# Transformer trunk: compressed attention, convolution, dense FFN and mixture-of-experts FFN

A Trainium2 kernel in Tile, and a series of changes to it. Each change is traced through the code, then its result is given.

The kernel walks `DEPTH` layers, each an attention and convolution phase followed by a dense FFN on even layers or eight experts on odd ones. `Stream` loads weights by DMA into nine `raw` slots and splits all but the `CMP_L` items into high and low F32R tiles in four `wh` and four `wl` slots, and `mm3` joins the parts with three matmuls into PSUM. In the expert layer, one-hot matrices gather 128 token slots per expert, seven chunks of 512 hidden columns are run, and `combine` adds the scaled results back into `xt`. Small jobs wait in the Python lists `beside`, `spread` and `side`, and `moe_in` and `run_side` pop them between matmuls. The framework derives waits and slot reuse from tile accesses, and a final dynamic loop handles experts with more than 128 tokens.

## The inputs

The reference program's inputs, by name, type and shape:

~~~text
x: float32 [1, 256, 1024]
positions: int32 [1, 256]
attn_norm_g: float32 [2, 1024]
ffn_norm_g: float32 [2, 1024]
w_in: float32 [2, 1024, 2328]
w_out: float32 [2, 1024, 1024]
q_norm_g: float32 [2, 64]
k_norm_g: float32 [2, 3, 64]
cmp_pos_k: float32 [2, 32, 64]
cmp_w1_k: float32 [2, 2048, 128]
cmp_w2_k: float32 [2, 128, 64]
cmp_pos_v: float32 [2, 32, 64]
cmp_w1_v: float32 [2, 2048, 128]
cmp_w2_v: float32 [2, 128, 64]
conv_w: float32 [2, 31, 512]
conv_b: float32 [2, 512]
conv_ln_g: float32 [2, 512]
conv_ln_b: float32 [2, 512]
ffn_w_gate: float32 [1, 1024, 3584]
ffn_w_up: float32 [1, 1024, 3584]
ffn_w_down: float32 [1, 3584, 1024]
moe_router: float32 [1, 1024, 8]
moe_w_gate: float32 [1, 8, 1024, 3584]
moe_w_up: float32 [1, 8, 1024, 3584]
moe_w_down: float32 [1, 8, 3584, 1024]
~~~

## The kernel

This version passes the check below. Parts that the changes do not touch are left out, as marked.

~~~python
import math
from contextlib import ExitStack
import numpy as np
import concourse.bass as bass
import concourse.tile as tile
from concourse import mybir
from concourse.bass import ds
from concourse._compat import with_exitstack
F32 = mybir.dt.float32
F32R = mybir.dt.float32r
I32 = mybir.dt.int32
BF16 = mybir.dt.bfloat16
AF = mybir.ActivationFunctionType
ALU = mybir.AluOpType
AX = mybir.AxisListType
PSUM = bass.MemoryType.PSUM
P = 128
D = 1024
S = 256
NB = 2
DK = 8
HEADS = 8
KV = 2
G = 4
HD = 64
NCMP = 15
CMP_LEN = 32
CONV_K = 31
FF = 3584
NE = 8
EPS = 1e-6
BIG = 1e30
HUGE = 3e38
INV_FREQ = (np.float32(500000.0) ** (np.float32(-2.0) * np.arange(8, dtype=np.float32)
                                     / np.float32(16.0))).astype(np.float32)
TWO_PI_HI = 6.28125
TWO_PI_MID = 1.93500518798828125e-3
TWO_PI_LO = 3.0199159819e-7
MAGIC = 12582912.0
TINY = 1.1754943508222875e-38
RAW = 9
WB = 4
CMP_L = 16
NDT = (17, 16)
SEQ = """
# ... lines 46 to 54 left out
BOUNDS = {("attn", 0): "ooooozyoomxohahmhmqhmhuhhth", ("ffn", 0): "oooozyooooaxmhhqhmhuhmhhht",
          ("attn", 1): "ooooozsrooxoamltqk"}
T2 = 8
def sub_ap(t, offset, ap):
    return bass.AP(tensor=t.tensor, offset=t.offset + offset, ap=ap)
@with_exitstack
def trunk(ctx: ExitStack, tc: tile.TileContext, x, positions, attn_norm_g, ffn_norm_g, w_in, w_out,
# ... lines 62 to 65 left out
    DEPTH = w_in.shape[0]
    const = ctx.enter_context(tc.tile_pool(name="const", bufs=1))
    par = ctx.enter_context(tc.tile_pool(name="par", bufs=1))
    rawp = ctx.enter_context(tc.tile_pool(name="rawp", bufs=RAW))
    wp = ctx.enter_context(tc.tile_pool(name="wp", bufs=WB))
    keep = ctx.enter_context(tc.tile_pool(name="keep", bufs=1))
    act2 = ctx.enter_context(tc.tile_pool(name="act2", bufs=2))
    nsm = ctx.enter_context(tc.tile_pool(name="nsm", bufs=2))
    pa = ctx.enter_context(tc.tile_pool(name="pa", bufs=2, space=PSUM))
    pb = ctx.enter_context(tc.tile_pool(name="pb", bufs=2, space=PSUM))
    pacc = ctx.enter_context(tc.tile_pool(name="pacc", bufs=2, space=PSUM))
    manual = ExitStack()
    manual.enter_context(tc.manual_schedule())
    def bank_a(name="ma"):
        return pa.tile([P, 512], F32, name=name, tag="ma")
    def bank_b(name="mb"):
        return pb.tile([P, 512], F32, name=name, tag="mb")
    def acc_bank(name="acc"):
        return pacc.tile([P, 2, 512], F32, name=name, tag="acc")
    def w_rows(w, k0, nk, c0, ncol):
        return w[k0 * P:(k0 + nk) * P, c0:c0 + ncol].rearrange("(k p) c -> p k c", p=P)
    def in_items(layer):
        w = w_in[layer]
        its = [(w_rows(w, 0, DK, 512, 256), DK, 256)]
        def conv_in(pair):
            return [(w_rows(w, 0, DK, 1304 + part * 512 + pair * 256, 256), DK, 256) for part in range(2)]
        def rows(c0):
            return [(w_rows(w, kk * 4, 4, c0, 512), 4, 512) for kk in range(2)]
# ... lines 94 to 105 left out
    def down_items(wd, fc):
        return [(w_rows(wd, fc * 4 + kk * 2, 2, 0, D), 2, D) for kk in range(2)]
    def down_first(layer, left, fc):
        return layer % 2 == 1 and left == 0 and fc == 6
    items = []
    for layer in range(DEPTH):
        items += in_items(layer)
        i = layer // 2
        if layer % 2 == 0:
            sets = [(ffn_w_gate[i], ffn_w_up[i], ffn_w_down[i])]
        else:
            sets = [(moe_w_gate[i, e], moe_w_up[i, e], moe_w_down[i, e]) for e in range(NE)]
        prev = None
        for e, ws in enumerate(sets):
            for fc in range(7):
                down = down_items(*prev) if prev else []
                mix = mix_items(*ws, fc)
                items += down + mix if down_first(layer, len(sets) - 1 - e, fc) else mix + down
                prev = ws[2], fc
        items += down_items(*prev)
    class Stream:
        def __init__(self):
            self.raws, self.parts, self.loaded, self.freed, self.split = {}, [], 0, 0, 0
            self.order = [[n for n, it in enumerate(items) if it[1] != CMP_L], [n for n, it in enumerate(items) if it[1] == CMP_L]]
        def load(self):
            while self.loaded < len(items) and self.loaded - self.freed < RAW:
                src, na, nn = items[self.loaded]
                r = rawp.tile([P, 2048], F32, name="raw").rearrange("p (a n) -> p a n", a=na)
                if na == CMP_L:
                    for half in range(2):
                        nc.sync.dma_start(r[half * 64:half * 64 + 64], src[half])
                else:
                    nc.sync.dma_start(r, src)
                self.raws[self.loaded] = r
                self.loaded += 1
        def free(self, n):
            del self.raws[n]
            self.freed += 1
        def whole(self):
            n = self.order[1].pop(0)
            return n, self.raws[n]
        def convert(self, upto):
            while self.split < min(upto, 2 * len(self.order[0])):
                ri, half = divmod(self.split, 2)
                ri = self.order[0][ri]
                if half == 0:
                    self.load()
                _, na, nn = items[ri]
                per = na // 2
                r = self.raws[ri][:, half * per:(half + 1) * per]
                h = wp.tile([P, per, nn], F32R, name="wh", tag="wh")
                lo = wp.tile([P, per, nn], F32R, name="wl", tag="wl")
# ... lines 158 to 163 left out
        def take(self, ahead=WB):
            if not self.parts:
                self.convert(self.split + 1)
            g, h, lo = self.parts.pop(0)
            self.convert(g + ahead)
            return h, lo
        def more(self, n=1):
            self.convert(self.split + n)
        def take_group(self, n):
            return [self.take(WB - j) for j in range(n)]
    stream = Stream()
    side = []
    def run_side(n=1):
        for _ in range(min(n, len(side))):
            side.pop(0)()
    xt = keep.tile([P, NB, D], F32, name="xt")
    nc.sync.dma_start(xt[:, 0], x[0, :P])
    def bcast_row(name, src_ap, off, n, eng, tag=None):
        t = par.tile([P, n], F32, name=name, tag=tag or name)
        eng.dma_start(t, sub_ap(src_ap, off, [[0, P], [1, n]]))
        return t
    pos_i = const.tile([P, NB], I32, name="pos_i")
    nc.scalar.dma_start(pos_i, positions.rearrange("o (b p) -> p (o b)", p=P))
    posc_i = const.tile([NCMP, 1], I32, name="posc_i")
# ... lines 188 to 192 left out
    jp = const.tile([P, P], F32, name="jp")
    nc.gpsimd.iota(jp, pattern=[[1, P]], base=0, channel_multiplier=-1,
                   allow_small_or_imprecise_dtypes=True)
    iot = const.tile([P, P], F32, name="iot")
    nc.gpsimd.iota(iot, pattern=[[1, P]], base=0, channel_multiplier=0,
                   allow_small_or_imprecise_dtypes=True)
    cend = const.tile([P, NB, 16], F32, name="cend")
    nc.gpsimd.iota(cend, pattern=[[-P, NB], [16, 16]], base=31, channel_multiplier=-1,
                   allow_small_or_imprecise_dtypes=True)
    hq = const.tile([P, HEADS], F32, name="hq")
    nc.gpsimd.iota(hq, pattern=[[-16, HEADS]], base=0, channel_multiplier=1,
                   allow_small_or_imprecise_dtypes=True)
    ltm = const.tile([P, NE, NE], F32, name="ltm")
    nc.gpsimd.iota(ltm, pattern=[[1, NE], [-1, NE]], base=0, channel_multiplier=0,
                   allow_small_or_imprecise_dtypes=True)
    nhalf = const.tile([P, 2 * HEADS], F32, name="nhalf")
    nc.vector.memset(nhalf, -0.5)
    ones = const.tile([P, P], F32, name="ones")
    nc.vector.memset(ones, 1.0)
    ident = const.tile([P, P], F32, name="ident")
    nc.vector.tensor_scalar(ident, jp, 0.0, None, op0=ALU.is_equal)
    upper = const.tile([P, P], F32, name="upper")
    nc.vector.tensor_scalar(upper, jp, 0.0, None, op0=ALU.is_gt)
    def rsqrt_mean(dst, ss, n):
        w = ss.shape[-1]
        p = ss.shape[0]
        nc.vector.tensor_scalar(dst, ss, 1.0 / n, EPS, op0=ALU.mult, op1=ALU.add)
        nc.gpsimd.tensor_tensor(dst, dst, nhalf[:p, :w], op=ALU.pow)
    def evac_split(hi, lo, src):
        nc.scalar.copy(hi, src)
        nc.vector.tensor_tensor(lo, src, hi.bitcast(F32), op=ALU.subtract)
    def mm3(dst, ah, al, bh, bl, start, stop, skip=False):
        nc.tensor.matmul(dst, ah, bh, start=start, stop=False, skip_group_check=skip)
        nc.tensor.matmul(dst, ah, bl, start=False, stop=False, skip_group_check=skip)
        nc.tensor.matmul(dst, al, bh, start=False, stop=stop, skip_group_check=skip)
    def pad_to(pool, n):
        t = pool.tile([P, n // 4], F32, name="pad", bufs=1)
        nc.gpsimd.memset(t[:, :1], 0.0)
    def act_pair(name):
        h = act2.tile([P, DK, S], F32R, name=name + "H", tag="actH")
        lo = act2.tile([P, DK, S], F32R, name=name + "L", tag="actL")
        return h, lo
    def transpose_split(src, hi, lo, bank):
        pt = bank("pt").rearrange("p (k t) -> p k t", k=4)
        for k in range(4):
            nc.tensor.transpose(pt[:, k], src[:, k * P:(k + 1) * P], ident)
        evac_split(hi, lo, pt)
    class Norm:
        def __init__(self, g, hi, lo, res=None):
            self.g, self.hi, self.lo, self.res = g, hi, lo, res
            self.ss = nsm.tile([P, NB, 2], F32, name="ss")
            self.rs = nsm.tile([P, NB], F32, name="rs")
            self.xn = {}
        def add(self, b):
            for n in range(2):
                ns = slice(n * 512, (n + 1) * 512)
                nc.vector.tensor_tensor(xt[:, b, ns], xt[:, b, ns], self.res[b][:, n], op=ALU.add)
        def square(self, b):
            for n in range(2):
                junk = nsm.tile([P, 512], BF16, name="junk", bufs=1)
# ... lines 253 to 256 left out
            rsqrt_mean(rs, rs, D)
        def scale(self, b):
            if self.res:
                self.add(b)
            self.square(b)
        def mul(self, b):
            t = self.xn[b] = nsm.tile([P, D], F32, name="xn")
            for n in range(2):
                ns = slice(n * 512, (n + 1) * 512)
                nc.vector.scalar_tensor_tensor(t[:, ns], xt[:, b, ns], self.rs[:, b:b + 1], self.g[:, ns],
                                               op0=ALU.mult, op1=ALU.mult)
        def tr(self, b, banks):
            t = self.xn.get(b, xt[:, b])
            for n in range(2):
                ks, bs = slice(n * 4, n * 4 + 4), slice(b * P, (b + 1) * P)
                transpose_split(t[:, n * 512:(n + 1) * 512], self.hi[:, ks, bs], self.lo[:, ks, bs],
                                banks[n])
        def turn(self, b, banks):
            self.mul(b)
            self.tr(b, banks)
    def boundary(key, nrm, tails, heads, banks, **more):
        ops = dict(o=lambda: tails.pop(0)(), h=lambda: heads.pop(0)(), m=stream.more,
                   z=lambda: nrm.scale(0), y=lambda: nrm.mul(0), x=lambda: nrm.tr(0, banks),
# ... lines 280 to 284 left out
    later = {}
    def load_params(layer, alloc, eng):
        n = str(layer)
        qg[layer] = qg0 if layer == 0 else bcast_row("qg", q_norm_g, layer * HD, HD, eng)
        crow[layer] = alloc([34, 512], "crow" + n)
        eng.dma_start(crow[layer][0:31], conv_w[layer])
        for i, t in enumerate((conv_b, conv_ln_g, conv_ln_b)):
            eng.dma_start(crow[layer][31 + i:32 + i], t[layer][None, :])
        wgt[layer] = alloc([P, DK, 24], "wgt" + n)
        eng.dma_start(wgt[layer], w_rows(w_in[layer], 0, DK, 1280, 24))
        posr[layer] = alloc([32, 2, 2, HD], "posr" + n)
        for i, t in enumerate((cmp_pos_k, cmp_pos_v)):
            eng.dma_start(posr[layer][:, i], sub_ap(t, layer * CMP_LEN * HD, [[HD, CMP_LEN], [0, 2], [1, HD]]))
        kg[layer] = bcast_row("kg" + n, k_norm_g, layer * 3 * HD, 3 * HD, eng, tag="kg").rearrange(
            "p (s d) -> p s d", s=3)
    def load_w2(layer):
        w2[layer] = par.tile([P, 2, HD], F32, name="w2" + str(layer), tag="w2")
        for i, t in enumerate((cmp_w2_k, cmp_w2_v)):
            nc.sync.dma_start(w2[layer][:, i], t[layer])
    invf = const.tile([P, 8], F32, name="invf")
    for j in range(8):
        nc.vector.memset(invf[:, j:j + 1], float(INV_FREQ[j]))
    def rope_angles(name, n, cols, posi):
        posf = const.tile([n, cols], F32, name=name + "f")
        nc.vector.tensor_copy(posf, posi)
        ang = const.tile([n, cols, 8], F32, name=name + "a")
        for c in range(cols):
            nc.vector.tensor_scalar(ang[:, c], invf[:n], posf[:, c:c + 1], None, op0=ALU.mult)
        k = const.tile([n, cols, 8], F32, name=name + "k")
        nc.vector.tensor_scalar(k, ang, 1.0 / (2.0 * math.pi), MAGIC, op0=ALU.mult, op1=ALU.add)
        nc.vector.tensor_scalar(k, k, MAGIC, None, op0=ALU.subtract)
        for c in (TWO_PI_HI, TWO_PI_MID, TWO_PI_LO):
            nc.vector.scalar_tensor_tensor(ang, k, -c, ang, op0=ALU.mult, op1=ALU.add)
        lim = math.pi * (1.0 - 1e-7)
        nc.vector.tensor_scalar(ang, ang, lim, -lim, op0=ALU.min, op1=ALU.max)
        ca = const.tile([n, cols, 8], F32, name=name + "c")
        nc.vector.scalar_tensor_tensor(ca, ang, -1.0, ang, op0=ALU.mult, op1=ALU.max)
        nc.vector.tensor_scalar(ca, ca, -1.0, math.pi / 2.0, op0=ALU.mult, op1=ALU.add)
        later[name] = n, cols, name, ca, ang
    def rope_tables():
        def table(n, cols, name, ca, ang):
            cs = const.tile([n, cols, 2, 8], F32, name=name + "cs")
            sn = const.tile([n, cols, 2, 8], F32, name=name + "sn")
            nc.scalar.activation(cs[:, :, 0], ca, AF.Sin)
            nc.scalar.activation(sn[:, :, 1], ang, AF.Sin)
            nc.vector.tensor_copy(cs[:, :, 1], cs[:, :, 0])
            nc.vector.tensor_scalar(sn[:, :, 0], sn[:, :, 1], -1.0, None, op0=ALU.mult)
            return cs, sn
        for k in ("tok", "cmp"):
            later[k] = table(*later[k])
    def setup_masks():
        cmask = const.tile([P, P], F32R, name="cmask")
        nc.vector.tensor_scalar(cmask, upper, BIG, None, op0=ALU.mult)
        later["identR"] = const.tile([P, P], F32R, name="identR")
        nc.vector.tensor_copy(later["identR"], ident)
        swapm = const.tile([P, P], F32, name="swapm")
        nc.vector.tensor_tensor(swapm, jp, jp, op=ALU.mult)
        nc.vector.tensor_scalar(swapm, swapm, 4096.0, None, op0=ALU.is_equal)
        cmpm = const.tile([P, NB, 16], F32, name="cmpm")
        nc.vector.tensor_scalar(cmpm, cend, 0.0, BIG, op0=ALU.is_gt, op1=ALU.mult)
        nc.vector.memset(cmpm[:, :, NCMP:], BIG)
        cvalid = const.tile([P, NB], F32, name="cvalid")
        nc.vector.tensor_scalar(cvalid, cend[:, :, 0], 0.0, None, op0=ALU.is_le)
        hm = const.tile([P, HEADS], F32, name="hm")
        hm2 = const.tile([P, HEADS], F32, name="hm2")
        nc.vector.tensor_scalar(hm, hq, 0.0, None, op0=ALU.is_ge)
        nc.vector.tensor_scalar(hm2, hq, 16.0, None, op0=ALU.is_lt)
        nc.vector.tensor_tensor(hm, hm, hm2, op=ALU.mult)
        nc.vector.tensor_scalar(ltm, ltm, 0.0, None, op0=ALU.is_gt)
        later.update(cmask=cmask, swapm=swapm, cmpm=cmpm, cvalid=cvalid, hm=hm)
    def setup_q(layer):
        nc.vector.tensor_scalar(qg[layer], qg[layer], -0.125, None, op0=ALU.mult)
    def setup_layer(layer):
        n = str(layer)
        cw[layer] = par.tile([P, 4, 34], F32, name="cw" + n, tag="cw")
        cw5[layer] = par.tile([P, 4, 34], F32, name="cw5" + n, tag="cw5")
# ... lines 361 to 365 left out
        wgH[layer] = par.tile([P, DK, 24], F32R, name="wgH" + n, tag="wgH")
        wgL[layer] = par.tile([P, DK, 24], F32R, name="wgL" + n, tag="wgL")
        evac_split(wgH[layer], wgL[layer], wgt[layer])
        posT[layer] = par.tile([P, 2, 16], F32, name="posT" + n, tag="posT")
# ... lines 370 to 376 left out
    def rope(sm, v, cs, sn):
        n, h = v.shape[0], v.shape[1]
        t1 = sm.tile([P, HEADS, 16], F32, name="rope1", bufs=1)[:n, :h]
        t2 = sm.tile([P, HEADS, 16], F32, name="rope2", bufs=1)[:n, :h]
# ... lines 381 to 387 left out
    for layer in range(DEPTH):
        phase = ExitStack()
        act = phase.enter_context(tc.tile_pool(name="attn", bufs=1))
        sm = phase.enter_context(tc.tile_pool(name="attn_sm", bufs=2))
        def t2k(shape, name, dtype=F32):
            return sm.tile(shape, dtype, name=name, tag="t2k", bufs=T2)
        if layer == 0:
            nrm = Norm(gb0, *act_pair("hT"))
        else:
            nrm = Norm(gb, *act_pair("hT"), prev[0])
        hT, hTL = nrm.hi, nrm.lo
        def token_mm(dst, w, b, k):
            mm3(dst, hT[:, k, b * P:(b + 1) * P], hTL[:, k, b * P:(b + 1) * P], w[0], w[1], k == 0, k == DK - 1)
        if layer == 0:
            rope_angles("tok", P, NB, pos_i)
            nrm.scale(0)
            nrm.scale(1)
            load_params(0, t2k, nc.gpsimd)
            nrm.mul(0)
            stream.more()
            nrm.tr(0, (bank_a, bank_a))
            nrm.mul(1)
            stream.more()
        pq = [bank_b("pq") for _ in range(NB)]
        ws = []
        def q_head(k):
            ws.append(stream.take(0))
            if layer == 0 and k == 1:
                nrm.tr(1, (bank_a, bank_a))
                stream.more(2)
                rope_angles("cmp", NCMP, 1, posc_i)
            token_mm(pq[0], ws[k], 0, k)
        q_heads = [lambda k=k: q_head(k) for k in range(DK)]
        if layer == 0:
            for f in q_heads:
                f()
        else:
            boundary(("ffn", layer - 1), nrm, prev[1], q_heads, (bank_a, bank_a))
        if layer == 0:
            rope_tables()
            setup_q(0)
            setup_masks()
        for k in range(DK):
            token_mm(pq[1], ws[k], 1, k)
        cos_t, sin_t = later["tok"]
        cos_c, sin_c = later["cmp"]
        qT = act2.tile([P, HEADS, S], F32R, name="qT", tag="actH")
        qss = [sm.tile([P, HEADS], F32, name="qss") for _ in range(NB)]
        qn, qst = {}, {}
        def q_square(b):
            sq = t2k([P, HEADS, HD], "qsq")
            nc.scalar.activation(sq.rearrange("p h d -> p (h d)"), pq[b], AF.Square)
            nc.vector.tensor_reduce(qss[b], sq, AX.X, ALU.add)
            rsqrt_mean(qss[b], qss[b], HD)
        def q_rope(b):
            qn[b] = t2k([P, HEADS, HD], "qn")
            nc.vector.tensor_tensor(qn[b], pq[b].rearrange("p (h d) -> p h d", h=HEADS),
                                    qg[layer][:, None, :].to_broadcast([P, HEADS, HD]), op=ALU.mult)
            rope(sm, qn[b], cos_t[:, b], sin_t[:, b])
        def q_split(b):
            for half in range(2):
                hs = slice(half * G, half * G + G)
                v = qn[b][:, hs]
                nc.vector.tensor_tensor(v, v, qss[b][:, hs, None].to_broadcast([P, G, HD]), op=ALU.mult)
                t = qst[b, half] = t2k([P, G, 2, HD], "qst", F32R)
                nc.scalar.copy(t[:, :, 0], v)
            for half in range(2):
# ... lines 455 to 463 left out
        pus = {}
        def conv_proj(pair, n):
            part, k = divmod(n, DK)
            if n == 0:
# ... lines 468 to 476 left out
        hpad = act.tile([P, 4, S + CONV_K - 1], F32, name="hpad")
        nc.gpsimd.memset(hpad[:, :, :CONV_K - 1], 0.0)
        cv = nsm.tile([P, D], F32, name="cv", tag="xn").rearrange("p (c t) -> p c t", c=4)
        cvg = nsm.tile([P, D], F32, name="cvg", tag="xn").rearrange("p (c t) -> p c t", c=4)
        def glu(pair, pu):
            for c in range(2):
                th = t2k([P, S], "th")
# ... lines 484 to 500 left out
        def conv_enter():
            pcv["t"] = acc_bank("pcv").rearrange("p a (c t) -> p (a c) t", c=2)
        def conv_leave():
            pcv["both"], pcv["t"] = pcv["t"], None
        def tap_g(c, j, first):
# ... lines 506 to 508 left out
            else:
                tap = sm.tile([P, S], F32, name="tap", bufs=3)
# ... lines 511 to 530 left out
        def kv_proj(k):
            w = stream.take()
            for b in range(NB):
                token_mm(pk[b], w, b, k)
        kss = [sm.tile([P, 4], F32, name="kss") for _ in range(NB)]
        kT = act2.tile([P, 2, 2, KV, S], F32R, name="kT", tag="actL")
        v_sb = act.tile([P, NB, 2, P], F32, name="v_sb")
# ... lines 538 to 562 left out
        rsum = [sm.tile([P, HEADS, 3], F32, name="rsum") for _ in range(NB)]
# ... lines 564 to 567 left out
        def scores(i):
# ... lines 569 to 572 left out
            nm = sm.tile([P, hs, 2], F32, name="nm", bufs=4)
# ... lines 574 to 599 left out
        blk = act.tile([P, 2, 16, 32], F32, name="blk", tag="a4")
        gate = act.tile([P, NB, 24], F32, name="gate")
        gates = [gate[:, b].rearrange("p (h r) -> p h r", r=3) for b in range(NB)]
        def cmp_proj_out():
            kvc = kvg["kvc"] = t2k([P, 2, S], "kvc")
            nc.scalar.copy(kvc, kvg["p"][:, 0])
        def cmp_swap():
            nc.tensor.matmul(kvg["p"][:, 1], later["swapm"], kvg["kvc"], start=True, stop=True)
# ... lines 608 to 616 left out
        def gate_tanh():
            gT = kvg["gT"] = sm.tile([24, S], F32, name="gT", tag="row", bufs=1)
            nc.scalar.activation(gT, kvg["g"][:24, :S], AF.Tanh, scale=0.5)
# ... lines 620 to 627 left out
        kcT = act.tile([P, KV, 2, 16], F32R, name="kcT")
        vblk = act.tile([P, HEADS, HD], F32, name="vblk")
# ... lines 630 to 641 left out
        def cmp_gelu():
            ph = cmp_t["ph"]
            hx = sm.tile([P, 2, 32], F32, name="hx", bufs=1)
            nc.vector.tensor_copy(hx[:, :, :31], ph[:, :, :31])
            xg = sm.tile([P, 2, 30], F32, name="cg", bufs=1)
            for i in range(2):
                nc.vector.tensor_scalar(xg[:, i], hx[:, i, :30], hx[:, i, 30:31], None, op0=ALU.add)
            x3 = sm.tile([P, 2, 30], F32, name="cg3", bufs=1)
# ... lines 650 to 654 left out
            hr = sm.tile([P, KV, G, 16], F32, name="hr", bufs=1)
# ... lines 656 to 659 left out
        def cmp_heads():
# ... lines 661 to 667 left out
            kc = sm.tile([16, KV, HD], F32, name="kc", bufs=1)
# ... lines 669 to 671 left out
            sq = sm.tile([NCMP, KV, HD], F32, name="kcsq", tag="kcd", bufs=1)
            nc.vector.tensor_tensor(sq, kc[:NCMP], kc[:NCMP], op=ALU.mult)
            ss = sm.tile([NCMP, KV], F32, name="kcss")
            nc.vector.tensor_reduce(ss, sq, AX.X, ALU.add)
            rsqrt_mean(ss, ss, HD)
            vr = sm.tile([P, HD], F32, name="vr", tag="hx", bufs=1)
# ... lines 678 to 681 left out
        def cmp_norm():
# ... lines 683 to 687 left out
            kcd = cmp_t["kcd"] = sm.tile([16, KV, 2, HD], F32, name="kcd", bufs=1)
# ... lines 689 to 717 left out
        def cmp_scores(b):
# ... lines 719 to 721 left out
            sc = sm.tile([P, HEADS, 16], F32, name="scmp")
            nc.vector.tensor_tensor(sc, psc[:, :, 0], later["cmpm"][:, b][:, None, :].to_broadcast([P, HEADS, 16]), op=ALU.add)
            nc.vector.tensor_tensor(sc, psc[:, :, 1], sc, op=ALU.add)
            mn = sm.tile([P, HEADS], F32, name="mncmp")
            nc.vector.tensor_reduce(mn, sc, AX.X, ALU.min)
            nc.vector.tensor_tensor(sc, sc, mn[:, :, None].to_broadcast([P, HEADS, 16]), op=ALU.subtract)
            pcm = sm.tile([P, HEADS, 16], F32, name="pcmp")
            nc.scalar.activation(pcm, sc, AF.Exp, scale=-1.0)
            cst[b] = pcm
        def cmp_probs(b):
# ... lines 732 to 734 left out
            pcT = sm.tile([P, P], F32, name="pcT")
            nc.scalar.copy(pcT, ptc[:, :P])
            nc.vector.tensor_reduce(rsum[b][:, :, 0], pcm, AX.X, ALU.add)
            cfc = sm.tile([P, HEADS], F32, name="cfc")
# ... lines 739 to 742 left out
        def cmp_values(b):
            pcT, cfc = cst.pop(b)
            poc = bank_b("poc")
            nc.tensor.matmul(poc, pcT, vblk.rearrange("p h d -> p (h d)"), start=True, stop=True)
            o2 = t2k([P, HEADS, HD], "o2")
            nc.vector.tensor_tensor(o2, poc.rearrange("p (h d) -> p h d", h=HEADS),
                                    cfc[:, :, None].to_broadcast([P, HEADS, HD]), op=ALU.mult)
            nc.vector.tensor_tensor(ob[b], ob[b], o2, op=ALU.add)
        def join(b):
            cf = sm.tile([P, HEADS, 2], F32, name="cf")
            nc.vector.tensor_scalar(cf, rsum[b][:, :, 1:], TINY, None, op0=ALU.max)
            nc.vector.reciprocal(cf, cf)
            nc.vector.tensor_tensor(cf, cf, gates[b][:, :, 1:], op=ALU.mult)
            ob[b] = t2k([P, HEADS, HD], "o")
            for s in range(2):
                o = t2k([P, HEADS, HD], "o2") if s else ob[b]
                nc.vector.tensor_tensor(o, pos[b][:, s].rearrange("p (h d) -> p h d", h=HEADS),
                                        cf[:, :, s:s + 1].to_broadcast([P, HEADS, HD]), op=ALU.mult)
                if s:
                    nc.vector.tensor_tensor(ob[b], ob[b], o, op=ALU.add)
        def turn(b):
            bs = slice(b * P, (b + 1) * P)
            transpose_split(ob[b].rearrange("p h d -> p (h d)"), mix[:, 0:4, bs], mixL[:, 0:4, bs], bank_b)
        ln = {}
        def ln_merge(pair):
            c = slice(2 * pair, 2 * pair + 2)
            assert not vs[pair] and not gs[pair]
            src = cv[:, c] if pair else pcv["both"][:, c]
            nc.vector.tensor_tensor(cv[:, c], src, cvg[:, c], op=ALU.add)
        def ln_mean():
            pm = bank_b("pmean")
            for c in range(4):
                nc.tensor.matmul(pm[:, :S], ones, cv[:, c], start=(c == 0), stop=(c == 3))
            sqv = act.tile([P, 4, S], F32, name="sqv", tag="a4")
            for c in range(0, 4, 2):
                nc.vector.scalar_tensor_tensor(cv[:, c:c + 2], pm[:, None, :S].to_broadcast([P, 2, S]), -1.0 / 512,
                                               cv[:, c:c + 2], op0=ALU.mult, op1=ALU.add)
                nc.scalar.activation(sqv[:, c:c + 2], cv[:, c:c + 2], AF.Square)
            ln["sq"] = sqv
        def ln_var():
# ... lines 783 to 787 left out
            rv = sm.tile([P, NB], F32, name="rv")
# ... lines 789 to 867 left out
        act = phase.enter_context(tc.tile_pool(name="mixer", bufs=1))
        mx2 = phase.enter_context(tc.tile_pool(name="mixer2", bufs=2))
        sm = phase.enter_context(tc.tile_pool(name="mixer_sm", bufs=2))
        i = layer // 2
        nrm = Norm(None if layer % 2 else gf, *act_pair("hF"), pout)
        hT, hTL = nrm.hi, nrm.lo
        if layer % 2:
            hH = act.tile([P, NB, D], F32R, name="hH")
            hL = act.tile([P, NB, D], F32R, name="hL")
            lgT = act.tile([16, S], F32, name="lgT")
# ... lines 878 to 884 left out
        def split_hi(b):
            nc.scalar.copy(hH[:, b], xt[:, b])
        def split_lo(b, eng):
            eng.tensor_tensor(hL[:, b], xt[:, b], hH[:, b].bitcast(F32), op=ALU.subtract)
        hid = {}
        if layer % 2 == 0:
            pad_to(act, 384)
            gb = bcast_row("gb", attn_norm_g, (layer + 1) * D, D, nc.sync, tag="g")
            pd = [acc_bank("pd") for _ in range(NB)]
            load_params(layer + 1, lambda shape, name: act.tile(shape, F32, name=name), nc.sync)
            gk = act.tile([DK, P], F32, name="gk")
            nc.sync.dma_start(gk, ffn_norm_g[layer + 1].rearrange("(k p) -> k p", p=P))
            rt = act.tile([P, DK, NE], F32, name="rt")
            nc.sync.dma_start(rt, moe_router[0].rearrange("(k p) e -> p k e", p=P))
            def params_in():
# ... lines 900 to 903 left out
                gT = later["gT"] = par.tile([P, DK], F32, name="gT")
                nc.vector.tensor_copy(gT, pg[:, :DK])
                nc.vector.tensor_tensor(rt, rt, gT[:, :, None].to_broadcast([P, DK, NE]), op=ALU.mult)
                rt2 = later["rt2"] = par.tile([P, DK, 2 * NE], F32R, name="rt2")
                evac_split(rt2[:, :, :NE], rt2[:, :, NE:], rt)
                two = later["two"] = par.tile([16, NE], F32, name="two")
                nc.vector.tensor_scalar(two, jp[:16, :NE], -float(NE), None, op0=ALU.is_equal)
                nc.vector.tensor_tensor(two, two, ident[:16, :NE], op=ALU.add)
            def ffn_in(fc, beside=None):
# ... lines 913 to 924 left out
                fh = mx2.tile([P, 4, S], F32R, name="fh")
                fl = mx2.tile([P, 4, S], F32R, name="fl")
                for j in range(2):
                    sg = sm.tile([P, 2, S], F32, name="sg")
# ... lines 929 to 932 left out
            def ffn_first():
                pg = [bank_a("pgt") for _ in range(NB)]
                ws = []
                def head(k):
                    ws.append(stream.take(0))
                    token_mm(pg[0], ws[k], 0, k)
# ... lines 939 to 941 left out
                fh = mx2.tile([P, 4, S], F32R, name="fh")
                fl = mx2.tile([P, 4, S], F32R, name="fl")
                sgs = []
                pu = [bank_b("put") for _ in range(NB)]
                for k in range(DK):
                    w = stream.take()
                    for b in range(NB):
                        token_mm(pu[b], w, b, k)
                        if k < 1:
                            sgs.append(sm.tile([P, 512], F32, name="sgt", tag="sg"))
# ... lines 952 to 956 left out
            def ffn_turn(sgs, b):
                bs = slice(b * P, (b + 1) * P)
                transpose_split(sgs[b], hid[0][0][:, :, bs], hid[0][1][:, :, bs], bank_b)
# ... lines 960 to 993 left out
        lg = act.tile([P, NB, NE], F32, name="lg")
# ... lines 995 to 1003 left out
        rank = act.tile([P, NB, NE], F32, name="rank")
        other = lg[:, :, None, :].to_broadcast([P, NB, NE, NE])
        own = lg[:, :, :, None].to_broadcast([P, NB, NE, NE])
        gt = sm.tile([P, NB, NE, NE], F32, name="gt", bufs=1)
        eq = sm.tile([P, NB, NE, NE], F32, name="eq", bufs=1)
# ... lines 1009 to 1013 left out
        sel = act.tile([P, NB, NE], F32, name="sel")
# ... lines 1015 to 1018 left out
        tv = act.tile([P, NB, 1 + NE], F32, name="tv")
        ge = tv[:, :, 1:]
        nc.vector.tensor_copy(tv[:, :, 0], rs)
        mx = sm.tile([P, NB], F32, name="mx")
        nc.vector.tensor_reduce(mx, lg, AX.X, ALU.max)
        nc.vector.tensor_tensor(ge, lg, mx[:, :, None].to_broadcast([P, NB, NE]), op=ALU.subtract)
        stream.more()
        nc.scalar.activation(ge, ge, AF.Exp)
        nc.scalar.activation(mx, mx, AF.Silu)
        slot = act.tile([P, NB, NE], F32, name="slot")
        nc.vector.scalar_tensor_tensor(slot.rearrange("p b e -> p (b e)"), ppos[:, :2 * NE], 1.0,
                                       sel.rearrange("p b e -> p (b e)"), op0=ALU.add, op1=ALU.mult)
        nc.vector.tensor_scalar(slot, slot, 1.0, None, op0=ALU.subtract)
        pad_to(sm, 64)
        ohs = {}
        def one_hot(e):
            if e % 2 == 0:
                ohs[e // 2] = sm.tile([P, NB, 2, P], F32R, name="oh")
            for b in range(NB):
                nc.vector.tensor_scalar(ohs[e // 2][:, b, e % 2], iot, slot[:, b, e:e + 1], None, op0=ALU.is_equal)
        xgs, pds = {}, {}
        def gather(pair, banks):
            xg, xgL = act_pair("xg")
            for j in range(2):
                xgs[2 * pair + j] = xg[:, :, j * P:(j + 1) * P], xgL[:, :, j * P:(j + 1) * P]
            def unit(k):
                pgx = banks[k % 2]("pgx")[:, :2 * P]
                for m, src in enumerate((hH, hL)):
                    for b in range(NB):
                        nc.tensor.matmul(pgx, src[:, b, k * P:(k + 1) * P],
                                         ohs[pair][:, b].rearrange("p e s -> p (e s)"),
                                         start=(m == 0 and b == 0), stop=(m == 1 and b == 1))
                nc.scalar.activation(xg[:, k], pgx, AF.Copy, scale=gT[:, k:k + 1])
                nc.vector.scalar_tensor_tensor(xgL[:, k], pgx, gT[:, k:k + 1], xg[:, k].bitcast(F32),
                                               op0=ALU.mult, op1=ALU.subtract)
            return [lambda k=k: unit(k) for k in range(DK)]
# ... lines 1055 to 1060 left out
        sv = act.tile([P, NE, 1 + NE], F32, name="sv")
        srs = [sv[:, e, 0:1] for e in range(NE)]
        sgate = [sv[:, e, 1 + e:2 + e] for e in range(NE)]
        def gate_values():
            nc.vector.tensor_tensor(ge, ge, sel, op=ALU.mult)
            gs = sm.tile([P, NB], F32, name="gs")
# ... lines 1067 to 1069 left out
        def slot_scale():
# ... lines 1071 to 1073 left out
            nc.vector.tensor_copy(srs[0], ps)
        def slot_values(pair):
            ps = {}
            def unit(j):
                if j == 0:
                    ps["v"] = bank_b("psv")[:, :2 * (1 + NE)].rearrange("p (e n) -> p e n", e=2)
                for b in range(NB):
                    nc.tensor.matmul(ps["v"][:, j], ohs[pair].bitcast(F32)[:, b, j], tv[:, b],
                                     start=(b == 0), stop=(b == NB - 1))
                if j == 1:
                    nc.vector.tensor_copy(sv[:, 2 * pair:2 * pair + 2], ps["v"])
            return [lambda: unit(0), lambda: unit(1)]
        ov = act.tile([P, NE], F32, name="ov")
        orank = act.tile([P, NE], F32, name="orank")
        ostat = act.tile([P, 4], F32, name="ostat")
        ostat_i = act.tile([P, 4], I32, name="ostat_i")
        oslot = act.tile([P, NB, 3], F32, name="oslot")
        ogate = act.tile([P, NB, 3], F32, name="ogate")
        om = act.tile([P, 3, NE], F32, name="om")
        pad_to(act, 480)
        def overflow_a():
            pcnt = bank_b("pcnt")
            for b in range(NB):
                nc.tensor.matmul(pcnt[:, :NE], ones, sel[:, b], start=(b == 0), stop=(b == NB - 1))
            nc.vector.tensor_scalar(ov, pcnt[:, :NE], float(P), None, op0=ALU.is_gt)
            ovr = sm.tile([P, NE, NE], F32, name="ovr", bufs=1)
            nc.vector.tensor_tensor(ovr, ov[:, None, :].to_broadcast([P, NE, NE]), ltm, op=ALU.mult)
            nc.vector.tensor_reduce(orank, ovr, AX.X, ALU.add)
            nc.vector.tensor_reduce(ostat[:, 3:4], ov, AX.X, ALU.add)
        def overflow_b(j):
            nc.vector.scalar_tensor_tensor(om[:, j], orank, float(j), ov, op0=ALU.is_equal, op1=ALU.mult)
            t = sm.tile([P, NE], F32, name="omt")
            nc.vector.tensor_tensor(t, om[:, j], iot[:, :NE], op=ALU.mult)
            nc.vector.tensor_reduce(ostat[:, j:j + 1], t, AX.X, ALU.add)
            for src, dst in ((slot, oslot), (ge, ogate)):
                t = sm.tile([P, NB, NE], F32, name="omt2")
                nc.vector.tensor_tensor(t, src, om[:, j][:, None, :].to_broadcast([P, NB, NE]), op=ALU.mult)
                nc.vector.tensor_reduce(dst[:, :, j], t, AX.X, ALU.add)
        side += [gate_values]
# ... lines 1113 to 1115 left out
        def moe_in(e, fc, beside):
            xg, xgL = xgs[e]
            pgu = []
            last = (e, fc) == (NE - 1, 6)
            sg = sm.tile([P, 512], F32, name="sgm")
            for bank in (bank_a, bank_b):
                pg = bank("pg")
                for k in range(DK):
                    if first:
                        first.pop(0)()
                    if pgu and k == 2:
                        nc.scalar.activation(sg, pgu[0], AF.Silu, scale=srs[e])
                    wh, wl = stream.take(2 if last and pgu else WB)
                    mm3(pg, xg[:, k], xgL[:, k], wh, wl, k == 0, k == DK - 1)
                    if k % 2 and bank is bank_a and beside:
                        beside.pop(0)()
                    if k % 4 == 1 and spread:
                        spread.pop(0)()
                if (e, fc) == (0, 0) and bank is bank_a:
                    slot_scale()
                pgu.append(pg)
            for j in range(2 if last else 1):
                fs = slice(j * 256, (j + 1) * 256) if last else slice(0, 512)
                nc.vector.scalar_tensor_tensor(sg[:, fs], pgu[1][:, fs], srs[e], sg[:, fs],
                                               op0=ALU.mult, op1=ALU.mult)
            return sg
        def moe_tr(e, fc, sg):
            fh = mx2.tile([P, 4, P], F32R, name="fh")
            fl = mx2.tile([P, 4, P], F32R, name="fl")
            if (e, fc) == (NE - 1, 6):
                for j in range(2):
                    pt = bank_a("pt").rearrange("p (k t) -> p k t", k=4)[:, :2]
                    for k in range(2):
                        nc.tensor.transpose(pt[:, k], sg[:, (2 * j + k) * P:(2 * j + k + 1) * P], ident)
                    evac_split(fh[:, 2 * j:2 * j + 2], fl[:, 2 * j:2 * j + 2], pt)
                    stream.more()
            else:
                transpose_split(sg, fh, fl, bank_a)
            hid[e, fc] = fh, fl
        def moe_out(e, fc, amid=None):
            fh, fl = hid.pop((e, fc))
            if fc == 0:
                pds[e] = [acc_bank("pd")[:, 0] for _ in range(2)] if e == NE - 1 else acc_bank("pd")
            pd = pds[e] if e == NE - 1 else [pds[e][:, n] for n in range(2)]
            def mm(w, k, n):
                ns = slice(n * 512, (n + 1) * 512)
                mm3(pd[n], fh[:, k], fl[:, k], w[0][:, ns], w[1][:, ns], fc == 0 and k == 0, fc == 6 and k == 3)
            if (e, fc) != (NE - 1, 6):
                for k in range(4):
                    w = stream.take()
                    if amid and k == 2:
                        amid()
                    for n in range(2):
                        mm(w, k, n)
                if fc == 6:
                    scaled(e, 0)
                    scaled(e, 1)
            else:
                ws = stream.take_group(4)
                for n in range(2):
                    for k in range(3):
                        mm(ws[k], k, n)
                for n in range(2):
                    mm(ws[3], 3, n)
                    scaled(e, n)
        ohTs, ys, pcs = {}, {}, {}
        def turn_one_hot(e):
            pt = bank_b("poh").rearrange("p (b t) -> p b t", b=4)
            for b in range(NB):
                nc.tensor.transpose(pt[:, b], ohs[e // 2].bitcast(F32)[:, b, e % 2], ident)
            ohTs[e] = sm.tile([P, NB, P], F32R, name="ohT")
            nc.scalar.copy(ohTs[e], pt[:, :NB])
        def scaled(e, n):
            if n == 0:
                ys[e] = [nsm.tile([P, D], F32R, name=name, tag="xn") for name in ("yh", "yl")]
            yh, yl = [y[:, n * 512:(n + 1) * 512] for y in ys[e]]
            pd = pds[e][n] if e == NE - 1 else pds[e][:, n]
            nc.scalar.activation(yh, pd, AF.Copy, scale=sgate[e])
            nc.vector.scalar_tensor_tensor(yl, pd, sgate[e], yh.bitcast(F32),
                                           op0=ALU.mult, op1=ALU.subtract)
        def combine(e, n, b):
            ns = slice(n * 512, (n + 1) * 512)
            yh, yl = [y[:, ns] for y in ys[e]]
            if e == NE - 1:
                pc = bank_b("pcomb")
            else:
                if (n, b) == (0, 0):
                    pcs[e] = acc_bank("pcomb")
                pc = pcs[e][:, b]
            nc.tensor.matmul(pc, ohTs[e][:, b], yh, start=True, stop=False)
            nc.tensor.matmul(pc, ohTs[e][:, b], yl, start=False, stop=True)
            nc.vector.tensor_tensor(xt[:, b, ns], xt[:, b, ns], pc, op=ALU.add)
            if e == NE - 1:
                nc.sync.dma_start(out[0, b * P:(b + 1) * P, ns], xt[:, b, ns])
        prev = None
        beside, spread = [], []
        parts = [(n, b) for n in range(2) for b in range(NB)]
        for e in range(NE):
            for fc in range(7):
                if fc == 1 and e:
                    for n, b in parts:
                        if e < NE - 1:
                            spread.append(lambda: None)
                        spread.append(lambda e=e, n=n, b=b: combine(e - 1, n, b))
                if fc == 1 and e % 2 == 1 and e + 1 < NE:
                    one_hot(e + 1)
                    one_hot(e + 2)
                if fc == 2 and e % 2 == 1 and e + 1 < NE:
                    beside += gather((e + 1) // 2, (bank_b, bank_b))
                if fc == 4 and (e == 0 or e % 2 == 1 and e + 1 < NE):
                    beside += slot_values((e + 1) // 2)
                if fc == 5:
                    beside += [lambda e=e: turn_one_hot(e)]
                if down_first(layer, NE - 1 - e, fc):
                    moe_out(*prev)
                    sg = moe_in(e, fc, beside)
                    moe_tr(e, fc, sg)
                else:
                    sg = moe_in(e, fc, beside)
                    if prev is not None:
                        moe_out(*prev, lambda: moe_tr(e, fc, sg))
                    else:
                        beside += [lambda: None, lambda e=e, fc=fc, sg=sg: moe_tr(e, fc, sg)]
                run_side(2)
                prev = e, fc
        moe_out(*prev)
        for n, b in parts:
            combine(NE - 1, n, b)
        manual.close()
        n_over = nc.values_load(ostat_i[0:1, 3:4], min_val=0, max_val=3)
        def raw_tile(src, shape):
            r = rawp.tile([P, 2048], F32, name="raw").rearrange("p (a n) -> p a n", a=shape[0])
            nc.sync.dma_start(r, src)
            return r
        with tc.For_i(0, n_over) as j:
            e = nc.values_load(ostat_i[0:1, ds(j, 1)], engines=[mybir.EngineType.SP], min_val=0, max_val=NE - 1)
            io = sm.tile([P, P], F32, name="io", tag="gt", bufs=1)
            nc.vector.tensor_scalar(io, iot, float(P), None, op0=ALU.add)
            og = sm.tile([P, NB, 2], F32, name="og")
            nc.vector.tensor_copy(og[:, :, 0], ogate[:, :, ds(j, 1)].rearrange("p b o -> p (b o)"))
            nc.vector.tensor_copy(og[:, :, 1], rs)
            o2h = sm.tile([P, NB, 2, P], F32R, name="o2h", tag="oh")[:, :, 0]
# ... lines 1258 to 1265 left out
            og2 = sm.tile([P, 2], F32, name="og2")
            nc.vector.tensor_copy(og2, pog[:, :2])
            oT = sm.tile([P, NB, P], F32, name="oT", tag="ohT")
            nc.vector.tensor_copy(oT, pot[:, :NB])
            xo = act2.tile([P, DK, P], F32, name="xo", tag="actH")
# ... lines 1271 to 1279 left out
            for fc in range(7):
# ... lines 1281 to 1290 left out
                sg = sm.tile([P, 512], F32, name="sgm", bufs=2)
# ... lines 1292 to 1296 left out
                fo = mx2.tile([P, 4, P], F32, name="fo", tag="fh")
# ... lines 1298 to 1305 left out
            for n in range(2):
                yo = nsm.tile([P, D], F32, name="yo", tag="xn")[:, :512]
# ... lines 1308 to 1314 left out
_INS = ['x', 'positions', 'attn_norm_g', 'ffn_norm_g', 'w_in', 'w_out', 'q_norm_g', 'k_norm_g',
# ... lines 1316 to 1318 left out
_OUTS = [((1, 256, 1024), 'float32')]
def kernel(**inputs):
# ... lines 1321 to 1327 left out
    for name in _INS:
        a = _np.ascontiguousarray(inputs[name])
        arrays[f"in_{name}_dram"] = a
        args.append(nc.dram_tensor(f"in_{name}_dram", a.shape, _mybir.dt.from_np(a.dtype), kind="ExternalInput").ap())
    for i, (shape, dtype) in enumerate(_OUTS):
        dt = _mybir.dt.from_np(_np.dtype(dtype))
        args.append(nc.dram_tensor(f"out_{i}_dram", shape, dt, kind="ExternalOutput").ap())
# ... lines 1335 to 1339 left out
~~~

## The check

Each version is built for the chip and then run in the instruction-level simulator with its race detector on. The run must end, and the outputs must be finite and agree with the reference within bounds. A version can fail by a data race (a PSUM bank conflict among them), a semaphore race, a deadlock, NaN or inf, wrong values, a read of memory that it has not written, or a refusal by the build. The simulator fills memory that was never written with NaN and refuses most reads of bytes that still belong to an earlier tile. Tile gives a tile its slot at its first write; tiles of one tag take their slots in the order in which the code first writes them, while other ready work may be reordered; a deadlock over slots is found when the kernel is built.

## Change 1, to the kernel above

~~~diff
--- before.py
+++ after.py
@@ -225,9 +225,6 @@
         nc.tensor.matmul(dst, ah, bh, start=start, stop=False, skip_group_check=skip)
         nc.tensor.matmul(dst, ah, bl, start=False, stop=False, skip_group_check=skip)
         nc.tensor.matmul(dst, al, bh, start=False, stop=stop, skip_group_check=skip)
-    def pad_to(pool, n):
-        t = pool.tile([P, n // 4], F32, name="pad", bufs=1)
-        nc.gpsimd.memset(t[:, :1], 0.0)
     def act_pair(name):
         h = act2.tile([P, DK, S], F32R, name=name + "H", tag="actH")
         lo = act2.tile([P, DK, S], F32R, name=name + "L", tag="actL")
@@ -767,7 +764,7 @@
         def ln_merge(pair):
             c = slice(2 * pair, 2 * pair + 2)
             assert not vs[pair] and not gs[pair]
-            src = cv[:, c] if pair else pcv["both"][:, c]
+            src = cv[:, c] if pair else pcv["both" if "both" in pcv else "t"][:, c]
             nc.vector.tensor_tensor(cv[:, c], src, cvg[:, c], op=ALU.add)
         def ln_mean():
             pm = bank_b("pmean")
@@ -888,7 +885,6 @@
             eng.tensor_tensor(hL[:, b], xt[:, b], hH[:, b].bitcast(F32), op=ALU.subtract)
         hid = {}
         if layer % 2 == 0:
-            pad_to(act, 384)
             gb = bcast_row("gb", attn_norm_g, (layer + 1) * D, D, nc.sync, tag="g")
             pd = [acc_bank("pd") for _ in range(NB)]
             load_params(layer + 1, lambda shape, name: act.tile(shape, F32, name=name), nc.sync)
@@ -1029,7 +1025,6 @@
         nc.vector.scalar_tensor_tensor(slot.rearrange("p b e -> p (b e)"), ppos[:, :2 * NE], 1.0,
                                        sel.rearrange("p b e -> p (b e)"), op0=ALU.add, op1=ALU.mult)
         nc.vector.tensor_scalar(slot, slot, 1.0, None, op0=ALU.subtract)
-        pad_to(sm, 64)
         ohs = {}
         def one_hot(e):
             if e % 2 == 0:
@@ -1090,7 +1085,6 @@
         oslot = act.tile([P, NB, 3], F32, name="oslot")
         ogate = act.tile([P, NB, 3], F32, name="ogate")
         om = act.tile([P, 3, NE], F32, name="om")
-        pad_to(act, 480)
         def overflow_a():
             pcnt = bank_b("pcnt")
             for b in range(NB):
@@ -1213,19 +1207,12 @@
         for e in range(NE):
             for fc in range(7):
                 if fc == 1 and e:
-                    for n, b in parts:
-                        if e < NE - 1:
-                            spread.append(lambda: None)
-                        spread.append(lambda e=e, n=n, b=b: combine(e - 1, n, b))
+                    beside += [lambda e=e, n=n, b=b: combine(e - 1, n, b) for n, b in parts]
                 if fc == 1 and e % 2 == 1 and e + 1 < NE:
                     one_hot(e + 1)
                     one_hot(e + 2)
                 if fc == 2 and e % 2 == 1 and e + 1 < NE:
                     beside += gather((e + 1) // 2, (bank_b, bank_b))
-                if fc == 4 and (e == 0 or e % 2 == 1 and e + 1 < NE):
-                    beside += slot_values((e + 1) // 2)
-                if fc == 5:
-                    beside += [lambda e=e: turn_one_hot(e)]
                 if down_first(layer, NE - 1 - e, fc):
                     moe_out(*prev)
                     sg = moe_in(e, fc, beside)
@@ -1237,6 +1224,8 @@
                     else:
                         beside += [lambda: None, lambda e=e, fc=fc, sg=sg: moe_tr(e, fc, sg)]
                 run_side(2)
+                if fc == 5:
+                    turn_one_hot(e)
                 prev = e, fc
         moe_out(*prev)
         for n, b in parts:
~~~

The change deletes `pad_to` and its three calls, lets `ln_merge` fall back to `pcv["t"]`, queues `combine` on `beside` instead of `spread`, removes the loop's `slot_values` calls, and calls `turn_one_hot(e)` directly after `run_side(2)`. Two things are to be checked: whether every column of `sv` read through `srs` and `sgate` is written first, and whether `ohTs[e - 1]` and `ys[e - 1]` are live when `combine` runs.

`slot_values(pair)` holds the copy `nc.vector.tensor_copy(sv[:, 2 * pair:2 * pair + 2], ps["v"])`. The deleted line queued it for pairs 0, 1, 2 and 3, at `e` = 0, 1, 3 and 5, covering all 8 experts once. `slot_scale()` in `moe_in(0, 0)` still writes `srs[0]`, one of the 72 floats of `sv` per partition. In iteration (1, 0) the `bank_b` pass reaches `k == 2` and issues `nc.scalar.activation(sg, pgu[0], AF.Silu, scale=srs[e])` with `sv[:, 1, 0:1]`. Its writer was pair 0's copy, which is gone, so the bytes are still an earlier tile's and the simulator refuses the read. On a chip, stale bytes would scale the gate. `sgate[0]` in `scaled(0, 0)` comes later in that iteration with the same fault.

`turn_one_hot(e - 1)` runs at (e - 1, 5) and `scaled(e - 1, n)` at (e, 0). The four `combine` entries queued at (e, 1) are popped at `k` = 1, 3, 5, 7 of that `bank_a` pass. `ys[e]` claims the two `xn` slots only after iteration (e, 6), and `ohTs[e]` takes the other of two `ohT` slots. These operands are live; `sv` alone breaks.

Verdict: it reads memory that it has not written, or goes out of bounds.

Result: the version read memory that it had not written, or went out of bounds.

~~~text
RuntimeError: Attempt to read data for sbuf tensor sv_5771 (id: 846) accessed memory that's potentially conflicting with
  - prT_5399 (line 390, id: 796)
~~~

## Change 2, to the kernel above

~~~diff
--- before.py
+++ after.py
@@ -127,8 +127,8 @@
         def __init__(self):
             self.raws, self.parts, self.loaded, self.freed, self.split = {}, [], 0, 0, 0
             self.order = [[n for n, it in enumerate(items) if it[1] != CMP_L], [n for n, it in enumerate(items) if it[1] == CMP_L]]
-        def load(self):
-            while self.loaded < len(items) and self.loaded - self.freed < RAW:
+        def load(self, most=len(items)):
+            while self.loaded < most and self.loaded - self.freed < RAW:
                 src, na, nn = items[self.loaded]
                 r = rawp.tile([P, 2048], F32, name="raw").rearrange("p (a n) -> p a n", a=na)
                 if na == CMP_L:
@@ -304,7 +304,7 @@
     invf = const.tile([P, 8], F32, name="invf")
     for j in range(8):
         nc.vector.memset(invf[:, j:j + 1], float(INV_FREQ[j]))
-    def rope_angles(name, n, cols, posi):
+    def rope_angles(name, n, cols, posi, amid=None):
         posf = const.tile([n, cols], F32, name=name + "f")
         nc.vector.tensor_copy(posf, posi)
         ang = const.tile([n, cols, 8], F32, name=name + "a")
@@ -313,6 +313,8 @@
         k = const.tile([n, cols, 8], F32, name=name + "k")
         nc.vector.tensor_scalar(k, ang, 1.0 / (2.0 * math.pi), MAGIC, op0=ALU.mult, op1=ALU.add)
         nc.vector.tensor_scalar(k, k, MAGIC, None, op0=ALU.subtract)
+        if amid:
+            amid()
         for c in (TWO_PI_HI, TWO_PI_MID, TWO_PI_LO):
             nc.vector.scalar_tensor_tensor(ang, k, -c, ang, op0=ALU.mult, op1=ALU.add)
         lim = math.pi * (1.0 - 1e-7)
@@ -399,24 +401,27 @@
         def token_mm(dst, w, b, k):
             mm3(dst, hT[:, k, b * P:(b + 1) * P], hTL[:, k, b * P:(b + 1) * P], w[0], w[1], k == 0, k == DK - 1)
         if layer == 0:
-            rope_angles("tok", P, NB, pos_i)
-            nrm.scale(0)
-            nrm.scale(1)
-            load_params(0, t2k, nc.gpsimd)
+            setup_masks()
+            rope_angles("tok", P, NB, pos_i, lambda: nrm.scale(0))
             nrm.mul(0)
             stream.more()
             nrm.tr(0, (bank_a, bank_a))
-            nrm.mul(1)
             stream.more()
+            rope_angles("cmp", NCMP, 1, posc_i)
+            nrm.scale(1)
+            load_params(0, t2k, nc.gpsimd)
         pq = [bank_b("pq") for _ in range(NB)]
         ws = []
         def q_head(k):
             ws.append(stream.take(0))
+            token_mm(pq[0], ws[k], 0, k)
             if layer == 0 and k == 1:
+                stream.more()
+            if layer == 0 and k == 3:
+                nrm.mul(1)
+                stream.more()
+            if layer == 0 and k == 5:
                 nrm.tr(1, (bank_a, bank_a))
-                stream.more(2)
-                rope_angles("cmp", NCMP, 1, posc_i)
-            token_mm(pq[0], ws[k], 0, k)
         q_heads = [lambda k=k: q_head(k) for k in range(DK)]
         if layer == 0:
             for f in q_heads:
@@ -426,7 +431,6 @@
         if layer == 0:
             rope_tables()
             setup_q(0)
-            setup_masks()
         for k in range(DK):
             token_mm(pq[1], ws[k], 1, k)
         cos_t, sin_t = later["tok"]
~~~

The change gives `load` a `most` parameter and reorders layer 0's opening, moving `setup_masks`, `rope_angles`, `nrm.scale`, `load_params` and the `stream.more` calls, placing `nrm.mul(1)` inside `q_head`, and shifting the `nrm.tr(1)` there from `k == 1` to `k == 5`. Two things are to be checked: whether the `wh` and `wl` tiles held by `ws` fit in `WB` slots until `pq[1]` has read them, and whether `hT` and `hTL` are filled before each `token_mm`.

`pq[0]` and `pq[1]` are 512 columns wide and sum over `DK` = 8 slices. An item from `rows` has `na` = 4, so `per` = 2: each `wh` and `wl` tile carries two slices, and eight slices take four tiles of each, equal to `WB`. Two `stream.more()` calls precede `pq`; those at `k == 1` and `k == 3` supply slices 4, 5 and 6, 7 before their heads. `stream.take(0)` asks for nothing ahead, and the `pq[1]` loop makes no stream call, so the slots hold. The default `most=len(items)` keeps the old bound.

`nrm.tr(0, ...)` fills columns 0 to 127 of `hT` and `hTL` before the first head, and pass 0 reads only these. `scale(1)` precedes the heads, `mul(1)` follows `k == 3`, and `tr(1)` after `k == 5` fills columns 128 to 255 before pass 1. It falls inside the open `pq[0]` group but writes `ma` banks; the Trainium skill's page "PSUM — Partial Sum Buffer" confines a clear to its own 2 KiB bank.

`setup_masks` reads constants written above it, both `rope_angles` calls precede `rope_tables()`, and `load_params(0, ...)`, which sets `qg[0]`, still precedes `setup_q(0)`.

Verdict: it passes the check.

Result: the version passed the check.

## Change 3, to the kernel above

~~~diff
--- before.py
+++ after.py
@@ -1213,19 +1213,12 @@
         for e in range(NE):
             for fc in range(7):
                 if fc == 1 and e:
-                    for n, b in parts:
-                        if e < NE - 1:
-                            spread.append(lambda: None)
-                        spread.append(lambda e=e, n=n, b=b: combine(e - 1, n, b))
+                    beside += [lambda e=e, n=n, b=b: combine(e - 1, n, b) for n, b in parts]
                 if fc == 1 and e % 2 == 1 and e + 1 < NE:
                     one_hot(e + 1)
                     one_hot(e + 2)
                 if fc == 2 and e % 2 == 1 and e + 1 < NE:
                     beside += gather((e + 1) // 2, (bank_b, bank_b))
-                if fc == 4 and (e == 0 or e % 2 == 1 and e + 1 < NE):
-                    beside += slot_values((e + 1) // 2)
-                if fc == 5:
-                    beside += [lambda e=e: turn_one_hot(e)]
                 if down_first(layer, NE - 1 - e, fc):
                     moe_out(*prev)
                     sg = moe_in(e, fc, beside)
@@ -1237,6 +1230,8 @@
                     else:
                         beside += [lambda: None, lambda e=e, fc=fc, sg=sg: moe_tr(e, fc, sg)]
                 run_side(2)
+                if fc == 5:
+                    turn_one_hot(e)
                 prev = e, fc
         moe_out(*prev)
         for n, b in parts:
~~~

The change queues the `combine` calls on `beside` instead of `spread`, removes the expert loop's `slot_values` calls, and calls `turn_one_hot(e)` directly after `run_side(2)` at `fc == 5`. Two things are to be checked: whether `ohTs[e - 1]` and `ys[e - 1]` are written and still hold their slots when `combine(e - 1, n, b)` runs, and whether every `sv` column read through `srs` and `sgate` is written before its first read.

`turn_one_hot(e - 1)` now writes `ohTs[e - 1]` at the end of iteration (e - 1, 5), and `moe_out(e - 1, 6)` writes `ys[e - 1]` through `scaled` in iteration (e, 0). The four `combine` entries queued at (e, 1) pop at `k` = 1, 3, 5, 7 of that `bank_a` pass. The eight `gather` units queued at `fc == 2` are gone after `fc == 3`, so nothing stands ahead of them. `ys[e]` takes the two `xn` slots after iteration (e, 6), and `ohTs[e]` takes the other `ohT` slot. This place holds.

`srs[e]` is `sv[:, e, 0:1]` and `sgate[e]` is `sv[:, e, 1 + e:2 + e]`. Of `sv`, `slot_scale()` writes `srs[0]` only; the copy in `unit(1)` of `slot_values` wrote two experts' nine columns each, and the removed line queued it for all four pairs. At (1, 0), `moe_in` issues the `AF.Silu` activation at `k == 2` of the `bank_b` pass with `scale=srs[1]`. That column has lost its writer, so the bytes still belong to an earlier tile and the read is refused. `scaled(0, 0)` follows with `sgate[0]`, equally unwritten. A chip would scale by stale data.

Verdict: it reads memory that it has not written, or goes out of bounds.

Result: the version read memory that it had not written, or went out of bounds.

~~~text
RuntimeError: Attempt to read data for sbuf tensor sv_5775 (id: 848) accessed memory that's potentially conflicting with
  - prT_5401 (line 393, id: 797)
~~~
